# A change to a kernel

A Trainium2 kernel in raw Bass. Each change is traced through the code before it is run; then its result is given, and at the end why.

## The inputs

From the reference program:

~~~python
D_MODEL = 1024
BATCH = 1
SEQ = 256
DEPTH = 1
CHUNK = 64
MEM_LEN = 256
FOX_HEADS = 8
FOX_HEAD_DIM = 64
FOX_WIDTH = FOX_HEADS * FOX_HEAD_DIM
POOL_WIDTH = D_MODEL - FOX_WIDTH
POOL_WINDOWS = (2, 4, 8, 16)
POOL_GROUPS = len(POOL_WINDOWS)
POOL_GROUP_DIM = POOL_WIDTH // POOL_GROUPS
IN_COLS = 3 * FOX_WIDTH + POOL_WIDTH + FOX_HEADS
MEM_HEADS = 4
MEM_HEAD_DIM = 128
MEM_WIDTH = MEM_HEADS * MEM_HEAD_DIM
D_FF = ((-(-8 * D_MODEL // 3) + 255) // 256) * 256
Q_BLOCK = 128
EPS = 1e-6
DEPTH_2 = 2
N_A_LAYERS = DEPTH_2 // 2
N_B_LAYERS = DEPTH_2 - N_A_LAYERS
HEAD_DIM = 64
N_HEADS = D_MODEL // (2 * HEAD_DIM)
D_FF_2 = 2816
CONV_WIDTH = 3
NORM_EPS = 1e-6
_drawn_inputs = setup_inputs
def setup_inputs(seed=0):
    out = dict(first_inputs(seed))
    for name, value in second_inputs(seed + 1).items():
        if name != "x":
            out[name + "_2"] = value
    return out
def setup_inputs(seed=0):
    import zlib
    import numpy as np
    out = dict(_drawn_inputs(seed))
    spreads = {}
    factors = {'g_q_fox': 3.135,
     'g_k_fox': 3.151,
     'g_mem_q': 6.713,
     'g_mem_kv': 4.337,
     'g_q_mem': 6.553,
     'g_k_mem': 6.325,
     'g_ffn': 5.26,
     'kv_norm_g_2': 28.392,
     'attn_subln_g_2': 39.512,
     'norm_g_2': 6.601,
     'attn_lambda_2': 8.0}
    for name, (base, spread) in spreads.items():
        noise = np.random.default_rng([zlib.crc32(name.encode()), seed]).standard_normal(out[name].shape)
        drawn = base * np.exp(spread * noise) if base else spread * noise
        out[name] = __import__('jax').numpy.asarray(drawn.astype(out[name].dtype))
    for name, factor in factors.items():
        out[name] = (out[name] * factor).astype(out[name].dtype)
    return out
~~~

## The kernel

This version passes the check below. Parts that the changes do not touch are left out, as marked.

~~~python
import math
from contextlib import ExitStack
import numpy as np
import concourse.bass as bass
from concourse import mybir
F32 = mybir.dt.float32
F32R = mybir.dt.float32r
ALU = mybir.AluOpType
ACT = mybir.ActivationFunctionType
AX = mybir.AxisListType
P = 128
S = 256
# ... lines 13 to 15 left out
HALF = 512
FOX_H, FOX_DH = 8, 64
MEM_H, MEM_DH = 4, 128
DIFF_H, DIFF_DH = 8, 64
# ... lines 20 to 27 left out
U_FFN = (20, 53, 102, 135, 184)
# ... lines 29 to 44 left out
ST = {n: i for i, n in enumerate(["h0", "mem", "h1", "h2", "h3", "y0", "h4", "y1", "h5", "y2", "h6", "y3",
# ... lines 46 to 51 left out
G_MIX, G_MEMKV, G_MEMQ, G_FFN, G_KV, G_POOL, G_SUB, G_QF, G_KF, G_QM, G_KM = (
# ... lines 53 to 57 left out
def build(nc, a, out):
    lambda_init = 0.8 - 0.6 * math.exp(-0.3)
    SUB_M = 1.0 / (1.0 - lambda_init) ** 2
    slopes = [2.0 ** (-8.0 * (h + 1) / DIFF_H) for h in range(DIFF_H)]
    ctx = ExitStack()
    with ctx:
        def sb(name, shape, dt=F32):
            return ctx.enter_context(nc.sbuf_tensor(name, shape, dt))
        def sem(name):
            return ctx.enter_context(nc.semaphore(name))
# ... lines 68 to 74 left out
        Z = sb("Z", [P, TOKS, 4 * HALF])
        QT = sb("QT", [P, 8, S])
        KT = sb("KT", [P, 8, S])
# ... lines 78 to 82 left out
        ahi = sb("act_hi", [P, 2 * S], F32R)
        alo = sb("act_lo", [P, 2 * S], F32R)
# ... lines 85 to 90 left out
        gains = sb("gains", [P, 176])
        grow1 = sb("grow1", [P, P])
        grow2 = sb("grow2", [P, P])
        ident = sb("ident", [P, P])
# ... lines 95 to 106 stand in the diff
        wfhi = sb("wf_hi", [P, KD, FOX_H], F32R)
        wflo = sb("wf_lo", [P, KD, FOX_H], F32R)
        bf = sb("b_forget", [P, FOX_H])
        lamp = sb("lamp", [P, 4, DIFF_DH])
        lam4 = sb("lam4", [P, 4])
        SS = sb("row_squares", [P, len(ST), TOKS, 2])
        SV = sb("row_var", [P, len(ST), TOKS])
        RS = sb("row_rstd", [P, len(ST), TOKS])
# ... lines 115 to 123 left out
        nmax = sb("neg_max", [P, 32])
        lsum = sb("exp_sum", [P, 32])
        epsl = sb("eps_sum2", [P, 16])
        linv = sb("exp_inv", [P, 32])
        scores = [work[:, 384 * i:384 * i + 384] for i in range(4)]
# ... lines 129 to 134 left out
        qz_g = [QT[:, :, :].rearrange("p (c m) t -> p m c t", m=2),
# ... lines 136 to 140 left out
        kt_hi = KT[:, 4:8, :].rearrange("p c t -> p (c t)")
# ... lines 142 to 150 left out
        B = [ctx.enter_context(nc.psum_tensor(f"B{i}", [P, HALF], F32)) for i in range(6)]
        T = [ctx.enter_context(nc.psum_tensor(f"T{i}", [P, HALF], F32)) for i in range(2)]
        PAIR = [(B[0], B[1]), (B[2], B[3]), (B[4], B[5])]
        TURN = [T[0], T[1], B[4], B[5]]
        TURN_LATE = [T[0], T[1], B[2], B[3]]
        TURN_MEM = [T[1], B[5], B[4], B[2]]
# ... lines 157 to 162 left out
        MO0, MO1 = (B[2], B[3]), (B[0], B[1])
        MOP = ((MO0[0], MO1[0]), (MO0[1], MO1[1]))
        F0 = (B[3], B[0])
        AO = (PAIR[0], PAIR[2])
        w_loaded = [sem(f"w_loaded{s}") for s in range(RING)]
        w_hi, w_lo, w_used = sem("w_hi_written"), sem("w_lo_written"), sem("w_unit_used")
# ... lines 169 to 187 left out
        ht, ht_a, ht_d = sem("heads_turned"), sem("heads_T_bank0_out"), sem("heads_T_bank1_out")
# ... lines 189 to 194 left out
        mixed_ok, py_done = sem("pool_mixed"), sem("pool_product")
        mixed16_ok, pads16_ok = sem("widest_window_mixed"), sem("widest_window_pads_zero")
        at_s, at_m, at_x, at_e, at_r, at_c, at_v = (sem("scores_done"), sem("scores_masked"), sem("row_max_ready"),
                                                    sem("exp_done"), sem("probs_turned"), sem("probs_T_out"),
# ... lines 199 to 205 stand in the diff
        ao_t, ao_hi, ao_lo = sem("head_pair_turned"), sem("head_pair_T_hi_written"), sem("head_pair_T_lo_written")
        qz_ok = sem("query_halves_zeroed")
        lam_ok = sem("lambda_ready")
        gate_ok, act_ok, act_t, act_hi, act_lo = (sem("gate_ready"), sem("act_ready"), sem("act_turned"),
# ... lines 210 to 215 left out
        M_S, M_X, M_E, M_R = FOX_H, 2 * FOX_H, 2 * FOX_H, FOX_H
        D_S, D_X, D_E, D_R = M_S + MEM_H, M_X + MEM_H, M_E + 2 * MEM_H, M_R + MEM_H
        HT_QF, HT_KF, HT_KM, HT_QM, HT_KD, HT_QD = 0, 1, 2, 3, 4, 6
# ... lines 219 to 225 left out
        def _(sp):
            def load(u, slot, parts):
                if not (isinstance(u, int) and u < RING):
                    sp.wait_ge(w_lo, u - RING + 1)
                for dst, src in parts:
                    sp.dma_start(dst, src).then_inc(w_loaded[slot], 16)
            def k_unit(u, w, k0, col):
                v = w.rearrange("(k p) f -> p k f", p=P)
                r = raw[u % RING][:, :].rearrange("p (k c) -> p k c", k=4)
                load(u, u % RING, [(r[:, i:i + 2, :], v[:, k0 + i:k0 + i + 2, col:col + HALF]) for i in (0, 2)])
# ... lines 236 to 254 left out
            def k_groups(u0, w, cols):
                for g, col in enumerate(cols):
                    k_unit(u0 + 2 * g, w, 0, col)
                    k_unit(u0 + 2 * g + 1, w, 4, col)
# ... lines 259 to 288 left out
        def _(pool):
# ... lines 290 to 324 left out
            def windows():
                pool.wait_ge(pt_out, 2)
                pool.wait_ge(pads_ok, 3)
                for g, w in enumerate(WINDOWS[:3]):
                    src = poolT[g]
                    for level in range(g + 1):
                        d = 1 << level
                        dst = win[level % 2]
                        link(pool.tensor_tensor(dst[:, PAD:PAD + S], src[:, PAD:PAD + S], src[:, PAD - d:PAD + S - d],
                                                ALU.add))
                        src = dst
                    link(pool.tensor_scalar(wmean, src[:, PAD:PAD + S], 1.0 / w, 0.0, ALU.mult, ALU.add))
                    link(pool.tensor_tensor(wmean[:, 0:16], src[:, PAD:PAD + 16], cnt16[:, g, :], ALU.mult))
# ... lines 338 to 340 left out
            def rsqrt(dst, var, src, scale, eps, done):
                link(pool.tensor_scalar(var, src, scale, eps, ALU.mult, ALU.add))
                pool.tensor_tensor(dst, var, mhalf[:, 0:dst.shape[1]], ALU.pow).then_inc(done, 1)
            def row_stat(name):
                s = ST[name]
                for t in range(TOKS):
                    pool.wait_ge(ssq, 4 * s + 2 * t + 2)
                    v = SV[:, s, t:t + 1]
                    link(pool.tensor_scalar(v, SS[:, s, t, 0:1], SS[:, s, t, 1:2], MEAN[name] * EPS, ALU.add, ALU.add))
# ... lines 350 to 365 left out
            for t in range(TOKS):
                c = slice(t * MEM_H, t * MEM_H + MEM_H)
                pool.wait_ge(hn_sum, 3 + t + 1)
                link(pool.tensor_scalar(HV[:, 3, c], HS[:, 3, c], 1.0 / MEM_DH, EPS, ALU.mult, ALU.add))
# ... lines 370 to 380 left out
                pool.wait_ge(ev_d, EV_CIN + g + 1)
                pool.tensor_tensor(conv_places[g - 1], conv_places[g - 1], conv_places[g], ALU.mult).then_inc(conv_p, 1)
            row_stat("y1")
            post_gain(2, 0, 5)
# ... lines 385 to 402 stand in the diff
            pool.wait_ge(ht, 2 * HT_KD + 4)
            pool.wait_ge(rstd, 2 * ST["h7"] + 2)
            pool.memset(qz_g[1][DIFF_DH:P, 0], 0.0).then_inc(qz_ok, 1)
            pool.wait_ge(qz_ok, 5)
            pool.memset(qz_g[1][0:DIFF_DH, 1], 0.0).then_inc(qz_ok, 1)
            pool.wait_ge(qz_ok, 6)
            for p in range(4):
                c = slice(4 * p, 4 * p + 4)
                l0 = lsum[:, 8 * p:8 * p + 8].rearrange("p (h c t) -> p c t h", c=2, t=2)[:, 0]
                pool.wait_ge(at_e, D_E + 8 * (p + 1))
                e = epsl[:, c].rearrange("p (t h) -> p t h", t=2)
                link(pool.tensor_tensor(e, l0, l0, ALU.mult))
                pool.tensor_scalar(epsl[:, c], epsl[:, c], SUB_M * EPS, 0.0, ALU.mult, ALU.add).then_inc(eps_l, 1)
# ... lines 416 to 422 left out
        def _(act):
            act.dma_start(ident[:, :], a["c_ident"]).then_inc(in_id, 16)
# ... lines 425 to 427 left out
            def split(u, slot, n):
                act.wait_ge(w_loaded[slot], 32 * (n + 1))
                if not (isinstance(u, int) and u < RING):
                    act.wait_ge(w_used, u - RING + 1)
                act.activation(whi[slot][:, :], raw[slot][:, :], ACT.Copy).then_inc(w_hi, 1)
# ... lines 433 to 436 left out
            def turned_hi(name, gain_cols, t, k0=0, k1=KD):
                for k in range(k0, min(k1, CHUNKS[name])):
# ... lines 439 to 441 left out
                    act.activation(xhi[:, k, t * P:t * P + P], turn_banks(name)[k // 2][:, (k % 2) * P:(k % 2) * P + P], ACT.Copy,
                                   scale=gains[:, g:g + 1]).then_inc(xt_hi, 1)
            def tok_squares(stat, src, t, waits):
                for half in range(2):
# ... lines 446 to 449 left out
                    act.activation(junk[:, :], src(t, half), ACT.Square, scale=math.sqrt(MEAN[stat] / D),
                                   accum_out=SS[:, ST[stat], t, half:half + 1]).then_inc(ssq, 1)
# ... lines 452 to 454 left out
            def sum_squares(stat, reader, u_last, late_split=None, gain=0, pairs=PAIR):
# ... lines 456 to 460 left out
                tok_squares(stat, lambda t, half: pairs[half][t][:, :], 1, [(w_used, u_last + 1)] * 2)
# ... lines 462 to 467 left out
            def evac(e, u_last, dst, pair, stat):
                act.wait_ge(w_used, u_last + 1)
                act.wait_ge(rstd, 2 * ST[stat] + 1)
                act.activation(dst, pair[0][:, :], ACT.Copy, scale=RS[:, ST[stat], 0:1]).then_inc(ev_a, 1)
            def head_square(n, src, e):
# ... lines 473 to 476 left out
                act.activation(SQ[:, :].rearrange("p (t c) -> p t c", t=2), src, ACT.Square).then_inc(hn_sq, 1)
            def heads_out(n, dst, gain_col=None, scale=1.0, bank=T[0]):
                act.wait_ge(ht, 2 * n + 1)
                g = scale if gain_col is None else gains[:, gain_col:gain_col + 1]
                act.activation(dst, bank[:, :].rearrange("p (c t) -> p c t", c=2), ACT.Copy, scale=g)\
                    .then_inc(ht_a, 1)
            def mem_round_hi(r):
                t, k0 = r // 2, 4 * (r % 2)
                act.wait_ge(mem_t, r + 1)
                for j in range(4):
                    g = G_MEMKV + k0 + j
                    act.activation(yhi[:, k0 + j, t * P:t * P + P], T[1][:, j * P:j * P + P], ACT.Copy,
                                   scale=gains[:, g:g + 1]).then_inc(mem_hi, 1)
            def mem_squares(t):
                tok_squares("mem", lambda t, half: nat[:, t, half * HALF:half * HALF + HALF], t, [(in_mem[t], 16)] * 2)
            def fill_evac(g, dst, stat):
                act.wait_ge(fill_tok0, g + 1)
                act.wait_ge(rstd, 2 * ST[stat] + 1)
                act.activation(dst, FILL[0][:, :], ACT.Copy, scale=RS[:, ST[stat], 0:1]).then_inc(ev_a, 1)
            def fox_queries_out():
                act.wait_ge(ht, 2 * HT_QF + 1)
                act.wait_ge(qz_ok, 2)
                for m in range(2):
                    r = slice(m * FOX_DH, m * FOX_DH + FOX_DH)
                    ins = act.activation(qz_g[0][r, m, 0:2, :], T[0][r, :].rearrange("p (c t) -> p c t", c=2), ACT.Copy,
                                         scale=gains[r, G_QF:G_QF + 1])
                ins.then_inc(ht_a, 1)
            def probs_out(r0, i, cols, bank=None):
                act.wait_ge(at_r, r0 + i + 1)
                if i >= 2:
# ... lines 507 to 518 stand in the diff
                causal_exp(0, i, scores[i % 4])
            split_at(0)
            act.wait_ge(gain_ok, 2)
            turned_hi("x", lambda k: G_MIX + k, 0)
            split_at(1)
# ... lines 524 to 530 left out
            act.activation(wfhi[:, :, :], wf[:, :, :], ACT.Copy).then_inc(wf_hi_s, 1)
# ... lines 532 to 536 left out
            act.activation(fT[:, :], T[0][0:FOX_H, 0:S], ACT.Copy).then_inc(f_raw, 1)
            split_at(4, 5)
            act.wait_ge(f_out, 3)
            act.activation(fl[:, 2, :], fl[:, 1, :], ACT.Exp, scale=-1.0).then_inc(f_act, 1)
# ... lines 541 to 543 left out
            act.activation(fl[:, 3, :], fl[:, 2, :], ACT.Ln, bias=1.0).then_inc(f_act, 1)
# ... lines 545 to 552 left out
            act.activation(cT[:, :], B[3][0:CK, 0:S], ACT.Copy).then_inc(c_hi, 1)
            evac(EV_IN + 2, 5, Z[:, 0, 1536:2048], PAIR[2], "h0")
            heads_out(HT_KF, KT[:, 0:2, :], G_KF)
            split_at(8)
            fox_exp(0)
            for i in range(FOX_H):
# ... lines 559 to 578 left out
                elif i == 6:
                    act.wait_ge(py_done, 1)
                    act.wait_ge(w_used, U_IN + 8)
                    for g in range(4):
                        act.activation(xhi[:, 4 + g, :], B[g // 2][:, g % 2 * S:g % 2 * S + S], ACT.Copy,
                                       scale=gains[:, G_POOL + g:G_POOL + g + 1]).then_inc(pool_hi, 1)
# ... lines 585 to 595 left out
            def query_squares(t):
                act.wait_ge(*((w_used, U_MQ + 2) if t else (mq_tok0, 1)))
                act.wait_ge(rstd, 2 * ST["h1"] + t + 1)
                act.wait_ge(hn_sum, 3)
                act.activation(SQ[:, t * HALF:t * HALF + HALF], MQB[t][:, :], ACT.Square,
                               scale=RS[:, ST["h1"], t:t + 1]).then_inc(hn_sq, 1)
            def mem_exp(t, g):
                act.wait_ge(at_x, M_X + 2 * t + g + 1)
                for i in (2 * g, 2 * g + 1):
                    col = MEM_H * t + i
                    act.activation(mprobs[i][:, t * S:t * S + S], B[4 + g][:, i % 2 * S:i % 2 * S + S], ACT.Exp,
                                   bias=nmax[:, col:col + 1], accum_out=lsum[:, col:col + 1]).then_inc(at_e, 1)
            def mem_probs_out(t):
                if t:
                    act.wait_ge(at_v, FOX_H + 2)
                for g in range(2):
                    act.wait_ge(at_r, M_R + 2 * t + g + 1)
                    act.activation(pT[g][:, :], T[g][:, :], ACT.Copy).then_inc(at_c, 1)
# ... lines 614 to 625 left out
            act.activation(QT[:, 0:4, 0:P], T[0][:, :].rearrange("p (c t) -> p c t", c=4), ACT.Copy,
                           scale=gains[:, G_QM:G_QM + 1]).then_inc(ht_a, 1)
# ... lines 628 to 634 left out
            act.activation(memV[:, 0, :], MVB[0][:, :], ACT.Copy, scale=RS[:, ST["mem"], 0:1]).then_inc(ev_a, 1)
# ... lines 636 to 648 left out
            def kv_round_hi(r):
                t, k0 = r // 2, 4 * (r % 2)
                act.wait_ge(kv_t, r + 1)
                for j in range(4):
                    g = G_KV + k0 + j
                    ins = act.activation(yhi[:, k0 + j, t * P:t * P + P], T[1][:, j * P:j * P + P], ACT.Copy,
                                         scale=gains[:, g:g + 1])
                ins.then_inc(kv_hi, 1)
            def ffn(f, stat, reader, gain, k0=0, kv=False):
# ... lines 658 to 661 left out
                def gate_of(j, u, pair):
                    act.wait_ge(w_used, u + 1)
                    if not (isinstance(j, int) and j == 0 and f == 0):
                        act.wait_ge(act_ok, 2 * (FJ * f + j))
                    for t in range(TOKS):
                        act.activation(gate[:, t, :], pair[t][:, 0:256], ACT.Silu,
                                       scale=RS[:, ST[stat], t:t + 1]).then_inc(gate_ok, 1)
                def act_out(j, hi=ahi[:, :]):
                    act.wait_ge(act_t, FJ * f + j + 1)
                    act.activation(hi, T[0][:, :], ACT.Copy).then_inc(act_hi, 1)
# ... lines 672 to 702 left out
            def conv_u_out(p):
# ... lines 704 to 709 left out
                act.activation(uT[:, 2 * p % 4:2 * p % 4 + 2, 2:2 + S], u, ACT.Copy)
                for k in (2 * p, 2 * p + 1):
                    ins = act.activation(convx[:, k, :], u[:, k % 2, :], ACT.Copy,
                                         scale=gains[:, G_CONV + 16 + k:G_CONV + 17 + k])
                ins.then_inc(conv_u, 1)
            def conv_hi(p):
                act.wait_ge(conv_x, p + 1)
                act.wait_ge(w_used, U_CIN + 11 if p < 2 else U_CIN + 12)
                act.activation(xhi[:, 2 * p:2 * p + 2, :], convx[:, 2 * p:2 * p + 2, :], ACT.Copy).then_inc(xt_hi, 2)
# ... lines 719 to 740 left out
            sum_squares("y2", "ffn3", U_FFN[2] + 32)
            ffn(3, "h6", "ffn3", n2(1, 0), kv=True)
            sum_squares("y3", "q", U_FFN[3] + 32)
            def q_round_hi(j):
                act.wait_ge(q_t, j + 1)
                for c in range(2):
                    g = n2(1, 2) + 2 * j + c
                    ins = act.activation(xhi[:, 2 * j + c, :], T[j % 2][:, c * S:c * S + S], ACT.Copy,
                                         scale=gains[:, g:g + 1])
                ins.then_inc(q_hi, 1)
            def queries_out(g, bank):
                act.wait_ge(ht, 2 * (HT_QD + g) + 1)
# ... lines 753 to 760 stand in the diff
                h_squares("h7", "q", t)
            evac(EV_K, U_K + 1, k_nat[0][:, 0, :], PAIR[2], "h6")
            q_round_hi(0)
            q_round_hi(1)
# ... lines 765 to 769 left out
            heads_out(HT_KD, KT[:, 0:2, :], bank=B[4])
            split_at(U_V0)
            heads_out(HT_KD + 1, KT[:, 4:6, :])
# ... lines 773 to 778 left out
            def o_squares(p):
# ... lines 780 to 782 left out
                act.activation(osq[:, p % 2, :], B[p][:, :], ACT.Square).then_inc(hn_sq, 1)
            def heads_hi(p):
                act.wait_ge(ao_t, p + 1)
                act.activation(xhi[:, 2 * p:2 * p + 2, :], T[1][:, :].rearrange("p (c t) -> p c t", c=2), ACT.Copy,
                               scale=gains[:, G_SUB:G_SUB + 1]).then_inc(ao_hi, 1)
# ... lines 788 to 794 stand in the diff
            diff_exp(2)
            probs_out(D_R, 0, 384, T[0])
            diff_exp(3)
            split_at(U_V1 + 1)
            diff_exp(4)
# ... lines 800 to 835 left out
            sum_squares("y5", "out", U_FFN[4] + 32)
        @block.vector
        def _(dve):
# ... lines 839 to 871 left out
            def evac(e, u_last, dst, pair, stat):
                dve.wait_ge(w_used, u_last + 1)
# ... lines 874 to 885 left out
            def heads_out(n, dst, gain_col=None, scale=1.0, bank=T[1]):
                dve.wait_ge(ht, 2 * n + 2)
                g = scale if gain_col is None else gains[:, gain_col:gain_col + 1]
                dve.tensor_scalar(dst, bank[:, :].rearrange("p (c t) -> p c t", c=2), g, None, ALU.mult)\
                    .then_inc(ht_d, 1)
            def h_update(reader, u_last, t, pairs=PAIR):
                for half in range(2):
                    dve.wait_ge(*((w_used, u_last + 1) if t else (tok0_done, 2 * H_UP[reader] + half + 1)))
                    part = h[:, t, half * HALF:half * HALF + HALF]
                    dve.tensor_tensor(part, part, pairs[half][t][:, :], ALU.add).then_inc(h_up, 1)
            def post_update(b, stat, reader, t, pairs=PAIR):
# ... lines 897 to 906 left out
                for half in range(2):
                    c = slice(half * HALF, half * HALF + HALF)
                    dve.scalar_tensor_tensor(out=h[:, t, c], in0=tmp[:, half, :], scalar=RS[:, ST[stat], t:t + 1],
                                             in1=h[:, t, c], op0=ALU.mult, op1=ALU.add).then_inc(h_up, 1)
# ... lines 911 to 913 left out
            dve.memset(qz_g[0][FOX_DH:P, 0], 0.0).then_inc(qz_ok, 1)
            dve.memset(qz_g[0][0:FOX_DH, 1], 0.0).then_inc(qz_ok, 1)
# ... lines 916 to 926 left out
            def fill_evac(unit, dst, stat):
                dve.wait_ge(w_used, unit + 1)
                dve.wait_ge(rstd, 2 * ST[stat] + 2)
                dve.tensor_scalar(dst, FILL[1][:, :], RS[:, ST[stat], 1:2], None, ALU.mult).then_inc(ev_d, 1)
            def widest_window():
                src = poolT[3]
                for level in range(4):
                    d = 1 << level
                    dst = win16[level % 2]
                    link(dve.tensor_tensor(dst[:, PAD:PAD + S], src[:, PAD:PAD + S], src[:, PAD - d:PAD + S - d], ALU.add))
                    src = dst
                dve.scalar_tensor_tensor(out=mixT[:, 3, 16:S], in0=src[:, PAD + 16:PAD + S], scalar=1.0 / WINDOWS[3],
                                         in1=poolT[3][:, PAD + 16:PAD + S], op0=ALU.mult, op1=ALU.subtract)
# ... lines 940 to 945 stand in the diff
                    dve.tensor_reduce(nmax[:, col:col + 1], src[:, c0:c1], AX.X, ALU.max, negate=True)\
                        .then_inc(at_x, 1)
            def fox_max(i):
                dve.wait_ge(at_s, i + 1)
                if i >= 4:
                    dve.wait_ge(at_e, 2 * (i - 3))
                for t, c0, c1 in ((0, 0, 128), (1, 128, 384)):
                    dve.scalar_tensor_tensor(out=scores[i % 4][:, c0:c1], in0=B[i % 2][:, c0:c1],
                                             scalar=cn[:, t, i:i + 1], in1=foxmask[:, c0:c1], op0=ALU.add,
                                             op1=ALU.add).then_inc(at_m, 1)
                dve.wait_ge(at_m, 2 * i + 2)
                row_max(i, scores[i % 4])
# ... lines 958 to 971 left out
            for i in range(2):
                link(dve.tensor_tensor(work[:, 64 * i:64 * i + DIFF_DH], lamp[:, 2 * i, :], lamp[:, 2 * i + 1, :], ALU.mult))
                dve.reduce_sum(lam4[:, i:i + 1], work[:, 64 * i:64 * i + DIFF_DH], AX.X).then_inc(lam_ok, 1)
# ... lines 975 to 978 left out
            for t in range(TOKS):
                dve.scalar_tensor_tensor(out=f2[:, t, :], in0=T[1][:, 8 * t:8 * t + 8], scalar=RS[:, ST["h0"], t:t + 1],
                                         in1=bf[:, :], op0=ALU.mult, op1=ALU.add).then_inc(f_out, 1)
# ... lines 982 to 986 left out
            dve.scalar_tensor_tensor(out=lam4[:, 0:1], in0=lam4[:, 3:4], scalar=-lambda_init, in1=lam4[:, 2:3],
                                     op0=ALU.add, op1=ALU.subtract).then_inc(lam_ok, 1)
# ... lines 989 to 1007 left out
            dve.tensor_copy(cn[:, :, :], B[2][:, 0:16].rearrange("p (t c) -> p t c", t=2)).then_inc(c_out, 1)
            dve.wait_ge(c_hi, 1)
            low = slice(64, CK)
            dve.tensor_tensor(cT[low, :], B[3][low, 0:S], cT[low, :].bitcast(F32), ALU.subtract).then_inc(c_out, 1)
# ... lines 1012 to 1052 left out
            def values_out(e0, count, v0, heads, dh):
                dve.wait_ge(at_e, e0 + count)
# ... lines 1055 to 1072 left out
            def query_sum(t):
                c = slice(t * MEM_H, t * MEM_H + MEM_H)
                dve.wait_ge(hn_sq, 3 + t + 1)
                dve.tensor_reduce(HS[:, 3, c], SQ[:, t * HALF:t * HALF + HALF].rearrange("p (h d) -> p h d", d=MEM_DH),
                                  AX.X, ALU.add).then_inc(hn_sum, 1)
# ... lines 1078 to 1083 left out
            def mem_max(t, g):
                dve.wait_ge(at_s, M_S + 2 * t + g + 1)
                col = MEM_H * t + 2 * g
                dve.tensor_reduce(nmax[:, col:col + 2], B[4 + g][:, :].rearrange("p (h c) -> p h c", h=2), AX.X, ALU.max,
                                  negate=True).then_inc(at_x, 1)
            def mem_sums(t):
                c = slice(MEM_H * t, MEM_H * t + MEM_H)
                dve.wait_ge(at_e, M_E + MEM_H * t + MEM_H)
# ... lines 1092 to 1117 left out
            dve.wait_ge(w_used, U_MV1 + 1)
# ... lines 1119 to 1147 left out
            def ffn(f, stat, reader, gain, update=lambda t: None, late_split=None, kv=False):
# ... lines 1149 to 1158 left out
                def act_out(j, hi=ahi[:, :], lo=alo[:, :]):
                    dve.wait_ge(act_hi, FJ * f + j + 1)
                    dve.tensor_tensor(lo, T[0][:, :], hi.bitcast(F32), ALU.subtract).then_inc(act_lo, 1)
# ... lines 1162 to 1248 left out
                                                   op0=ALU.mult, op1=ALU.subtract)
                ins.then_inc(q_lo, 1)
            def queries_out(g, bank):
                dve.wait_ge(ht, 2 * (HT_QD + g) + 2)
# ... lines 1253 to 1260 stand in the diff
            split_at(U_K + 2, U_K + 3)
            evac(EV_K, U_K + 1, k_nat[0][:, 1, :], PAIR[2], "h6")
            q_round_lo(0)
            q_round_lo(1)
# ... lines 1265 to 1269 left out
            heads_out(HT_KD, KT[:, 2:4, :], bank=B[5])
            split_at(U_V0)
            heads_out(HT_KD + 1, KT[:, 6:8, :])
# ... lines 1273 to 1278 left out
            def combine(i):
                p0, p1 = probs[2 * i % 4], probs[(2 * i + 1) % 4]
                l0, l1 = slice(4 * i, 4 * i + 2), slice(4 * i + 2, 4 * i + 4)
                dve.wait_ge(at_e, D_E + 4 * i + 4)
                link(dve.reciprocal(linv[:, l1], lsum[:, l1]))
                link(dve.scalar_tensor_tensor(out=linv[:, l0], in0=lsum[:, l0], scalar=lam4[:, 0:1], in1=linv[:, l1],
                                              op0=ALU.mult, op1=ALU.mult))
                for t, c0, c1 in ((0, 0, 128), (1, 128, 384)):
                    dve.scalar_tensor_tensor(out=p0[:, c0:c1], in0=p1[:, c0:c1],
                                             scalar=linv[:, 4 * i + t:4 * i + t + 1], in1=p0[:, c0:c1],
                                             op0=ALU.mult, op1=ALU.add).then_inc(at_a, 1)
            def o_sum(p):
                c = slice(4 * p, 4 * p + 4)
                dve.wait_ge(hn_sq, HN_D + p + 1)
                link(dve.tensor_reduce(HS[:, 4, c], osq[:, p % 2, :].rearrange("p (h d) -> p h d", d=2 * DIFF_DH), AX.X,
                                       ALU.add))
                dve.wait_ge(eps_l, p + 1)
                dve.scalar_tensor_tensor(out=HV[:, 4, c], in0=HS[:, 4, c], scalar=SUB_M / (2 * DIFF_DH),
                                         in1=epsl[:, c], op0=ALU.mult, op1=ALU.add).then_inc(hn_sum, 1)
            def o_norm(p):
                dve.wait_ge(hn_r, HN_D + p + 1)
                r = HR[:, 4, 4 * p:4 * p + 4].rearrange("p (t h) -> p t h", t=TOKS).unsqueeze(3)
                dve.tensor_tensor(nat[:, :, p * S:p * S + S].rearrange("p t (h d) -> p t h d", d=P),
                                  B[p][:, :].rearrange("p (t h d) -> p t h d", t=TOKS, d=P),
                                  r.to_broadcast([P, TOKS, 2, P]), ALU.mult).then_inc(at_o, 1)
            def heads_lo(p):
                dve.wait_ge(ao_hi, p + 1)
                x = slice(2 * p, 2 * p + 2)
                dve.scalar_tensor_tensor(out=xlo[:, x, :], in0=T[1][:, :].rearrange("p (c t) -> p c t", c=2),
                                         scalar=gains[:, G_SUB:G_SUB + 1], in1=xhi[:, x, :].bitcast(F32),
                                         op0=ALU.mult, op1=ALU.subtract).then_inc(ao_lo, 1)
# ... lines 1310 to 1316 stand in the diff
            combine(0)
            diff_max(3)
            split_at(U_V1)
            diff_max(4)
# ... lines 1321 to 1363 left out
        def _(pe):
            def turn(name, t, j, src, waits):
# ... lines 1366 to 1379 left out
            def k_unit(u, banks, k0, hi=xhi, lo=xlo):
# ... lines 1381 to 1384 left out
                ins.then_inc(w_used, 1)
# ... lines 1386 to 1388 left out
            def first_group(u, name, banks, src, waits, halves=False, tok0=None, turned=False, turn_at=(5, 7)):
                for j in range(0 if turned else 2 if halves else 4):
                    turn(name, 0, j, src, waits)
                for t in range(TOKS):
                    for k in range(KD):
# ... lines 1394 to 1397 left out
                        if t and k % 4 == 3:
                            ins.then_inc(w_used, 1)
                        if tok0 and t == 0 and k == KD - 1:
                            ins.then_inc(tok0, 1)
                        if halves and t == 0 and k == 3:
                            turn(name, 0, 2, src, waits)
                            turn(name, 0, 3, src, waits)
                        if t == 0 and k in turn_at:
                            turn(name, 1, 2 * turn_at.index(k), src, waits)
                            turn(name, 1, 2 * turn_at.index(k) + 1, src, waits)
            def last_group(u, banks):
                for t in range(TOKS):
                    for k in range(KD):
# ... lines 1411 to 1413 left out
                        if t and k % 4 == 3:
                            ins.then_inc(w_used, 1)
# ... lines 1416 to 1422 left out
            def heads_turn(n, src, banks=T):
                for b in range(2):
                    for c in range(2):
                        for t in range(TOKS):
                            col = (2 * b + c) * P
# ... lines 1428 to 1430 left out
            def t_free_heads(n):
                pe.wait_ge(ht_a, n + 1)
# ... lines 1433 to 1441 left out
            def fill(n0, n1):
                for n in range(n0, n1):
# ... lines 1444 to 1456 left out
                    hi, lo = (yhi, ylo) if g else (xhi, xlo)
                    ins = product(FILL[t], u % RING, columns(k), k, t, k == 0, k == KD - 1, hi, lo)
                    if m % 8 == 7:
                        ins.then_inc(w_used, 1)
# ... lines 1461 to 1484 left out
            def pool_turn(b):
                for c in range(2):
                    for t in range(TOKS):
                        col = 1024 + (2 * b + c) * P
# ... lines 1489 to 1492 left out
            pe.transpose(T[0][:, 0:8], grow2[0:8, :], ident[0:8, 0:8]).then_inc(gain_T, 1)
# ... lines 1494 to 1518 left out
            ins.then_inc(w_used, 1)
# ... lines 1520 to 1549 left out
            for i in range(FOX_H):
# ... lines 1551 to 1561 left out
                pe.wait_ge(at_e, 2 * i + 2)
# ... lines 1563 to 1590 left out
            out_part(U_OUT, OUTP[0], 1, 4).then_inc(w_used, 1)
# ... lines 1592 to 1599 left out
            out_part(U_OUT + 1, OUTP[1], 1, 4).then_inc(w_used, 1)
# ... lines 1601 to 1608 left out
            out_part(U_OUT + 2, OUTP[0], 1, 0).then_inc(w_used, 1)
# ... lines 1610 to 1612 left out
            out_part(U_OUT + 3, OUTP[1], 1, 0).then_inc(w_used, 1)
# ... lines 1614 to 1617 left out
            def queries(t, k):
# ... lines 1619 to 1622 left out
                if t and k % 4 == 3:
                    ins.then_inc(w_used, 1)
# ... lines 1625 to 1635 left out
            def mem_turn(t):
                for g in range(2):
                    pe.wait_ge(at_e, M_E + MEM_H * t + 2 * g + 2)
# ... lines 1639 to 1660 left out
            def mem_out(t, half):
# ... lines 1662 to 1666 left out
                ins.then_inc(w_used if t else tok0_done, 1)
            def ffn0_first(t, k):
# ... lines 1669 to 1673 left out
                if t and k % 4 == 3:
                    ins.then_inc(w_used, 1)
# ... lines 1676 to 1682 left out
            mem_values_product(1, U_MV0, 0).then_inc(w_used, 1)
            for k in range(KD):
# ... lines 1685 to 1688 left out
                elif k == 5:
                    pe.wait_ge(ht_a, HT_QM + 1)
# ... lines 1691 to 1695 left out
            mem_values_product(1, U_MV1, 4).then_inc(w_used, 1)
# ... lines 1697 to 1731 left out
            def ffn(f, reader, waits, kv=False):
# ... lines 1733 to 1735 left out
                def up_unit(u, slot, k0):
# ... lines 1737 to 1740 left out
                    ins.then_inc(w_used, 1)
                def down(slot, t, half, first=False, last=False):
                    hi, lo = (last_hi, last_lo) if last else (ahi, alo)
# ... lines 1744 to 1768 left out
                def down_step(i, first):
# ... lines 1770 to 1773 left out
                    ins.then_inc(w_used, 1)
# ... lines 1775 to 1797 left out
                down(u % RING, 1, 1).then_inc(w_used, 1)
# ... lines 1799 to 1802 left out
                down(last % RING, 1, 1, last=True).then_inc(w_used, 1)
# ... lines 1804 to 1806 left out
            def conv_feed(p, is_b):
                if not is_b:
                    pe.wait_ge(conv_p, p // 2 + 1)
                    src = Z[:, :, 512:1024] if p < 2 else Z[:, :, 1536:2048]
                    if p >= 2:
                        pe.wait_ge(conv_x, p - 1)
                else:
                    evacuated(EV_CIN + (0 if p < 2 else 5))
                    src = Z[:, :, 0:512] if p < 2 else nat[:, :, 512:1024]
# ... lines 1816 to 1840 left out
            for k in range(KD):
# ... lines 1842 to 1847 left out
                if k % 4 == 3:
                    ins.then_inc(w_used, 1)
# ... lines 1850 to 1854 left out
            def q_round(j):
                if j >= 2:
                    pe.wait_ge(q_lo, j - 1)
                for k in (2 * j, 2 * j + 1):
                    for t in range(TOKS):
                        ins = pe.transpose(T[j % 2][:, (2 * (k % 2) + t) * P:(2 * (k % 2) + t) * P + P],
                                           h[:, t, k * P:k * P + P], ident[:, :])
                ins.then_inc(q_t, 1)
            def triples(u, banks, n0, n1, hi, lo):
                for n in range(n0, n1):
# ... lines 1865 to 1868 left out
                    ins = product(banks[t], (u + n // 8) % RING, columns(k), k, t, k == 0, k == KD - 1, hi, lo)
                    if m == 7:
                        ins.then_inc(w_used, 1)
            def out_heads(half, k, t):
                u = U_O + half + (0 if k < 4 else 2)
                ins = product(AO[half][t], u % RING, columns(k), k, t, k == 0, k == KD - 1)
                if k == KD - 1 or k == 3 and t:
                    ins.then_inc(w_used if t else tok0_done, 1)
            def heads_pair(p):
# ... lines 1878 to 1880 left out
                for c in range(2):
                    for t in range(TOKS):
                        ins = pe.transpose(T[1][:, (2 * c + t) * P:(2 * c + t) * P + P],
                                           nat[:, t, (2 * p + c) * P:(2 * p + c) * P + P], ident[:, :])
                ins.then_inc(ao_t, 1)
            def diff_scores(m):
                if m >= 2 * DIFF_H:
# ... lines 1888 to 1900 stand in the diff
                o = B[i // 2][:, :].rearrange("p (t h d) -> p t h d", t=TOKS, d=P)[:, :, i % 2, :]
                causal_values(i, o[:, 0], o[:, 1], VD[:, :, i * P:i * P + P])
            pe.wait_ge(kv_lo, 4)
            k_unit(U_K, PAIR[2], 0, yhi, ylo)
# ... lines 1905 to 1918 left out
            heads_turn(HT_KD + 1, k_nat[1])
            k_unit(U_Q0 + 1, PAIR[1], 4)
            k_unit(U_V0, PAIR[0], 0, yhi, ylo)
            evacuated(EV_Q0)
# ... lines 1923 to 1929 stand in the diff
            triples(U_Q1, PAIR[1], 0, 3, xhi, xlo)
            q_done, v_done = 3, 0
            def fill(i, part):
                nonlocal q_done, v_done
# ... lines 1934 to 1958 left out
                elif i == 7:
                    if part == 0:
                        pe.wait_ge(w_lo, U_O + 2)
                    pe.wait_ge(at_e, D_E + 30 + 2 * part)
                    for k in ((2, 3) if part else (0, 1)):
                        out_heads(1, k, 0)
            def turn_late_queries(b):
                for c in range(2):
                    for t in range(TOKS):
                        ins = pe.transpose(T[1][:, (2 * c + t) * P:(2 * c + t) * P + P],
                                           q_nat[1][:, t, (2 * b + c) * P:(2 * b + c) * P + P], ident[:, :])
                ins.then_inc(ht, 1)
            for i in range(DIFF_H):
# ... lines 1972 to 1975 left out
                elif i == 3:
                    pe.wait_ge(ht_a, HT_QD + 2)
# ... lines 1978 to 1983 left out
                if i == 4:
                    pe.wait_ge(ht_d, HT_QD + 2)
# ... lines 1986 to 2056 left out
~~~

## The check

Each version is built for the chip and then run in the instruction-level simulator with its race detector on. The run must end, and the outputs must be finite and agree with the reference within bounds. A version can fail by a data race, a semaphore race, a deadlock, NaN or inf, wrong values, a read of memory that it has not written, or a refusal by the build. The simulator fills memory that was never written with NaN and refuses most reads of bytes that still belong to an earlier tile.

## Change 1, to the kernel above

~~~diff
--- before.py
+++ after.py
@@ -95,12 +95,10 @@
         tri = sb("tri", [P, TOKS, S])
         foxmask = sb("foxmask", [P, 384])
         dist = sb("dist", [P, 384])
-        distr = sb("dist_rounded", [P, 384], F32R)
         CK = 64 + FOX_H
         SQ = tmp[:, :, :].rearrange("p t c -> p (t c)")
         sel = tmp[0:CK, :, :].rearrange("p t (h c) -> p (t h) c", c=P)
         selr = [t[0:CK, :].rearrange("p (h c) -> p h c", c=P) for t in (ahi, alo)]
-        slopeI = [t[:, :].rearrange("p (h c) -> p h c", c=P) for t in (ahi, alo)]
         cnt16 = sb("cnt16", [P, 4, 16])
         wpool = sb("wpool", [P, 4, P])
         wf = sb("wf", [P, KD, FOX_H])
@@ -199,7 +197,6 @@
                                                     sem("values_done"))
         at_o, at_a = sem("attention_out"), sem("diff_probs_ready")
         pads_ok = sem("pool_pads_zero")
-        alibi_ok = sem("alibi_ready")
         eps_l = sem("eps_sum2_ready")
         kv_t, kv_hi, kv_lo = sem("kv_chunks_turned"), sem("kv_T_hi_written"), sem("kv_T_lo_written")
         q_t, q_hi, q_lo = sem("q_chunks_turned"), sem("q_T_hi_written"), sem("q_T_lo_written")
@@ -385,18 +382,12 @@
             row_stat("h5")
             row_stat("y2")
             post_gain(3, 1, 1)
-            pool.tensor_copy(distr[:, :], dist[:, :]).then_inc(alibi_ok, 1)
             pool.wait_ge(w_used, U_COUT + 4)
-            pool.wait_ge(alibi_ok, 1)
             pool.memset(qz_g[0][DIFF_DH:P, 0], 0.0).then_inc(qz_ok, 1)
             pool.wait_ge(qz_ok, 3)
             pool.memset(qz_g[0][0:DIFF_DH, 1], 0.0).then_inc(qz_ok, 1)
             pool.wait_ge(qz_ok, 4)
             row_stat("h6")
-            pool.wait_ge(w_used, U_FFN[3] + 32)
-            for i in range(DIFF_H):
-                pool.tensor_scalar(slopeI[i // 4][:, i % 4, :], ident[:, :], slopes[i], 0.0, ALU.mult, ALU.add)\
-                    .then_inc(alibi_ok, 1)
             row_stat("y3")
             post_gain(4, 1, 3)
             row_stat("h7")
@@ -507,12 +498,12 @@
                     act.wait_ge(at_v, r0 + i - 1)
                 src = T[i % 2] if bank is None else bank
                 act.activation(pT[i % 2][:, 0:cols], src[:, 0:cols], ACT.Copy).then_inc(at_c, 1)
-            def causal_exp(x0, i, src):
+            def causal_exp(x0, i, src, sign=1.0):
                 act.wait_ge(at_x, x0 + 2 * i + 2)
                 for t, c0, c1 in ((0, 0, 128), (1, 128, 384)):
                     col = 2 * i + t
                     act.activation(probs[i % 4][:, c0:c1], src[:, c0:c1], ACT.Exp,
-                                   bias=nmax[:, col:col + 1], accum_out=lsum[:, col:col + 1]).then_inc(at_e, 1)
+                                   bias=nmax[:, col:col + 1], scale=sign, accum_out=lsum[:, col:col + 1]).then_inc(at_e, 1)
             def fox_exp(i):
                 if i >= 4:
                     act.wait_ge(at_r, i - 3)
@@ -753,8 +744,9 @@
                 act.wait_ge(qz_ok, 2 * g + 4)
                 for m in range(2):
                     r = slice(m * DIFF_DH, m * DIFF_DH + DIFF_DH)
-                    ins = act.activation(qz_g[g][r, m, 0:2, :], bank[r, :].rearrange("p (c t) -> p c t", c=2), ACT.Copy,
-                                         scale=DIFF_DH ** -0.5)
+                    for c in range(2):
+                        ins = act.activation(qz_g[g][r, m, c, :], bank[r, c * S:c * S + S], ACT.Copy,
+                                             scale=DIFF_DH ** -0.5 / slopes[4 * g + c])
                 ins.then_inc(ht_a, 1)
             split_at(U_K + 2, U_K + 3)
             for t in range(TOKS):
@@ -788,7 +780,7 @@
             def diff_exp(m):
                 if m >= 4:
                     act.wait_ge(at_r, D_R + m // 2 - 1)
-                causal_exp(D_X, m, B[4 + m % 2])
+                causal_exp(D_X, m, scores[m % 4], -1.0)
             diff_exp(0)
             diff_exp(1)
             split_at(U_V1)
@@ -940,6 +932,12 @@
                 link(dve.tensor_tensor(src[:, PAD:PAD + 16], src[:, PAD:PAD + 16], cnt16[:, 3, :], ALU.mult))
                 dve.tensor_tensor(mixT[:, 3, 0:16], src[:, PAD:PAD + 16], poolT[3][:, PAD:PAD + 16], ALU.subtract)\
                     .then_inc(mixed16_ok, 1)
+            def masked_max(i, src, mask, scale):
+                for t, c0, c1 in ((0, 0, 128), (1, 128, 384)):
+                    col = 2 * i + t
+                    dve.tensor_tensor_reduce(out=scores[i % 4][:, c0:c1], in0=src[:, c0:c1], in1=mask[:, c0:c1],
+                                             op0=ALU.add, op1=ALU.min, scale=scale, scalar=3.0e38,
+                                             accum_out=nmax[:, col:col + 1]).then_inc(at_x, 1)
             def row_max(i, src):
                 for t, c0, c1 in ((0, 0, 128), (1, 128, 384)):
                     col = 2 * i + t
@@ -1253,8 +1251,9 @@
                 dve.wait_ge(qz_ok, 2 * g + 4)
                 for m in range(2):
                     r = slice(m * DIFF_DH, m * DIFF_DH + DIFF_DH)
-                    ins = dve.tensor_scalar(qz_g[g][r, m, 2:4, :], bank[r, :].rearrange("p (c t) -> p c t", c=2),
-                                            DIFF_DH ** -0.5, None, ALU.mult)
+                    for c in (2, 3):
+                        ins = dve.tensor_scalar(qz_g[g][r, m, c, :], bank[r, (c - 2) * S:(c - 1) * S],
+                                                DIFF_DH ** -0.5 / slopes[4 * g + c], None, ALU.mult)
                 ins.then_inc(ht_d, 1)
             post_update(3, "y3", "q", 0)
             post_update(3, "y3", "q", 1)
@@ -1310,7 +1309,9 @@
             def diff_max(m):
                 if m < 2 * DIFF_H:
                     dve.wait_ge(at_s, D_S + m + 1)
-                    row_max(m, B[4 + m % 2])
+                    if m >= 4:
+                        dve.wait_ge(at_e, D_E + 2 * m - 6)
+                    masked_max(m, B[4 + m % 2], dist, -slopes[m // 2])
             diff_max(0)
             diff_max(1)
             diff_max(2)
@@ -1888,13 +1889,14 @@
                     return
                 c = m // 2
                 if m >= 2:
-                    pe.wait_ge(at_e, D_E + 2 * m - 2)
+                    pe.wait_ge(at_x, D_X + 2 * m - 2)
+                if m == DIFF_H:
+                    pe.wait_ge(qz_ok, 6)
+                    pe.wait_ge(ht_a, HT_QD + 2)
                 b = B[4 + m % 2]
                 q = qz_g[c // 4][:, m % 2, c % 4, :]
                 for t, lo, width in ((0, 0, P), (1, P, S)):
-                    pe.matmul(b[:, lo:lo + width], slopeI[c // 4][:, c % 4, :], distr[:, lo:lo + width], start=True,
-                              stop=False)
-                    ins = pe.matmul(b[:, lo:lo + width], q[:, t * P:t * P + P], KT[:, c, 0:width], start=False, stop=True)
+                    ins = pe.matmul(b[:, lo:lo + width], q[:, t * P:t * P + P], KT[:, c, 0:width], start=True, stop=True)
                 ins.then_inc(at_s, 1)
             def diff_values(i):
                 pe.wait_ge(at_c, D_R + i + 1)
@@ -1923,7 +1925,6 @@
             t_free_heads(HT_KD + 1)
             heads_turn(HT_QD, q_nat[0])
             k_unit(U_V0 + 1, PAIR[0], 4, yhi, ylo)
-            pe.wait_ge(alibi_ok, DIFF_H + 1)
             t_free_heads(HT_QD)
             diff_scores(0)
             diff_scores(1)
~~~

### Trace

1. The diff, in order.
 - `distr`, `slopeI` and semaphore `alibi_ok` go.
 - Pool loses the copy into `distr`, `wait_ge(alibi_ok, 1)`, `wait_ge(w_used, U_FFN[3] + 32)` and eight slope writes into `ahi`/`alo`.
 - `causal_exp` gains `sign`.
 - ACT and DVE `queries_out` scale per head by `DIFF_DH ** -0.5 / slopes[4 * g + c]`.
 - `diff_exp` reads `scores[m % 4]` with sign -1.0, not B[4 + m % 2].
 - `masked_max` is new; it writes `scores`, `nmax` and `at_x`.
 - `diff_max` gains a wait on `at_e` and calls `masked_max` with `dist`.
 - PE `diff_scores` waits on `at_x` instead of `at_e`, gains two waits at m = 8, and issues one matmul per part.
 - PE loses `wait_ge(alibi_ok, DIFF_H + 1)`.

2. Arithmetic. Before, the bank held slope·dist + 0.125·q·k. Now it holds 0.125·q·k/slope. `masked_max` adds `dist` and scales by `-slopes[m // 2]`, giving the negated score, and `op1=ALU.min` from 3.0e38 gives minus the row maximum. `row_max` with `negate=True` gave that same number. `causal_exp` then forms exp(-1·(-score) + nmax) = exp(score - max). This takes the scale to act before the reduction, as the argument names suggest; the Trainium skill does not describe this instruction. The sign is consistent, and fox keeps `sign=1.0`.

3. Is the slope index the same on both sides? m=0: c=0, `qz_g[0][:,0,0]`, slope 0. m=7: c=3, slope 3; DVE wrote c=3 with `slopes[3]` from columns 256:512. m=15: c=7, group 1, c%4=3, written with `slopes[4+3]`. Slopes are 2^-1 to 2^-8, so the division and multiplication are exact apart from the rounding of the sum with `dist`. At slope 1/256 a sum of a few thousand has an fp32 step near 2^-12, scaled back by 2^-8. At slope 1/2 the step is ordinary. So precision does not fall. Old slices `bank[r, :]` split as c=2 blocks of 256 are the new c·S:(c+1)·S and (c-2)·S:(c-1)·S. Indices agree.

4. Legality. `in0` is PSUM at partition 0 and `in1` SBUF; the Trainium skill's PSUM page permits one tensor input from PSUM. `out` is fp32 SBUF. `accum_out` is `nmax[:, col:col+1]`, col at most 31 of 32. The ACT slices start at partitions 0 and 64. Matmuls of 128 and 256 columns reach column 384 of a 512-column bank. Both parts now have `start=True`. The second clears written-bits for the bank but not the first part's data, and nothing accumulates later, so both parts survive.

5. Bank reuse. Could PE overwrite B[4] while it is read? The only reader is now `masked_max`. For m=2 PE waits `at_x` at D_X+2; max 0 increments twice, so D_X+2 means both parts of max 0. For m=8 it waits D_X+14: maxima 0 to 6. For m=15: D_X+28, maxima 0 to 13, covering B[5]'s m=13. `D_X = M_X + MEM_H` = 16+4, matching 16 fox and 4 memory increments, all from DVE. Each bank's previous reader has finished.

6. `scores` reuse. `scores[0]` is written by max 0 and again by max 4. DVE waits `at_e` at D_E+2·4-6 = D_E+2, the two increments of exp 0. m=8: D_E+10, exps 0 to 4. m=15: D_E+24, exps 0 to 11. The buffer is free each time. In the other direction exp m waits `at_x` at D_X+2m+2, attached to the instruction that writes `scores`, so data and statistic are both complete. The write-after-read is closed.

7. First use of the four buffers in this phase. They are slices of `work`, 1536 columns, last shown in use for fox scores and lambda products. The fox exps read them, and `values_out` and the memory phase wait `at_e` at or beyond those counts on DVE, which precedes this code. Lines 129 to 134, where other aliases of `work` may stand, are left out, so a conflict with another live view cannot be shown or excluded.

8. Did a PE `at_e` wait protect something else? `probs[m % 4]` reuse is held by `act.wait_ge(at_r, D_R + m // 2 - 1)`; at m=4 that is D_R+1, head 0 turned. `combine` waits its own `at_e` at D_E+4i+4. `out_heads(1, k, 0)` writes B[4] behind `at_e` at D_E+30, exp 14; exp 14 follows max 14, the last reader of B[4]. Those hold without the removed wait.

9. Removed `alibi_ok`. The copy and slope products have no consumer left: the printed readers were the deleted matmuls. Pool's `wait_ge(w_used, U_FFN[3] + 32)` guarded `ahi`/`alo`. Does anything behind it lean on that? `row_stat("y3")` waits `ssq` itself. The memset of `qz_g[1]` waits `ht` at 2·HT_KD+4, which PE increments after its FFN 3 work. The first `qz_g[0]` memset still waits `w_used` at U_COUT+4. `post_gain` has left-out lines, but its earlier calls stand without such a wait.

10. Does PE still see ready queries? Group 0: Pool raises `qz_ok` to 4, ACT and DVE wait 4, then raise `ht_a` and `ht_d`, and `t_free_heads(HT_QD)` stands directly before `diff_scores(0)`. Group 1 begins at m=8 with waits on `qz_ok` 6 and `ht_a` HT_QD+2. The loop already has `pe.wait_ge(ht_a, HT_QD + 2)` at i == 3. Pool's sixth increment depends on `ht` and the h7 statistic, both before this phase, and ACT's group-1 output itself waits for 6. For m=12 and up, DVE's half is behind `pe.wait_ge(ht_d, HT_QD + 2)` at i == 4. No added wait needs a score that it blocks.

11. Deadlock by the new DVE wait? DVE issues max 0, 1, 2, `combine(0)`, max 3, split, max 4. `combine(0)` already needs D_E+4, above max 4's D_E+2. Exps 0 and 1 need maxima 0 and 1 only, and PE needs only earlier maxima. For later heads max m asks for exp m-4, while the combine waits in the same stream ask for later exps than that. No cycle appears in the printed order.

12. Weighing: bank reuse, buffer reuse, sign, index and removed guards all close. The riskiest new access is DVE's write of `scores[m % 4]` against ACT's exp, closed by `dve.wait_ge(at_e, D_E + 2 * m - 6)`. What remains is an unseen alias of `work` and the builder's acceptance of the reducing instruction. The forecast is that the version passes.

Verdict before the run: it passes the check (chance of passing: 83 in 100).

### Result

The version passed the check. It also gave the right result on a Trainium2 chip.

## Why change 1 passed

A near version failed with a data race:

~~~text
RaceCondition: Single-core race (core 0)
READ(Z) without proper synchronization with prior op WRITE(Z) which is Activation instruction #637, but this READ is only synchronized with Activation instructions through #636.
Prior Instruction I-1918 : ACT Activation wait:S[query_halves_zeroed]>=6 out=[dt.float32@Z_set:[[4096, 64], [1, 256]]] in=[dt.float32@T1_set:[[512, 64], [1, 256]], 0, 4, 0] func=ActivationFunctionType.Copy 
[cut]
~~~

From that version to this one:

~~~diff
--- before.py
+++ after.py
@@ -1893,4 +1893,5 @@
                 if m == DIFF_H:
                     pe.wait_ge(qz_ok, 6)
+                    pe.wait_ge(ht_a, HT_QD + 2)
                 b = B[4 + m % 2]
                 q = qz_g[c // 4][:, m % 2, c % 4, :]
~~~

The weak place is the first read of the second query group. `queries_out(1, ...)` on ACT writes `qz_g[1]`, and `diff_scores(8)` on PE reads `qz_g[1][:, 0, 0, :]`.

Before the change, PE waited at m = 8 for `at_e` at D_E+14, the exps 0 to 6. ACT issues both the exps and the query copies, so that wait likely covered the copies too; their place in ACT's stream is not printed. The new wait, `at_x` at D_X+14, counts DVE maxima. Maximum 6 itself waits only for D_E+6, the exps 0 to 2.

`pe.wait_ge(qz_ok, 6)` proves Pool's zeroing, which ACT also waits for before it writes, so it cannot order ACT's copies. `pe.wait_ge(ht_a, HT_QD + 2)` does: its eighth increment hangs on the last of ACT's four copies.

The near version lacked that line. Its message names an ACT write into Z from T1 with a wait on `query_halves_zeroed` at 6, likely the first copy of group 1. The reader is not named, and is likely the m = 8 matmul. The same wait at `i == 3` stood in that version too; the race shows that it did not cover this read, so it likely came after it (the calls between are not printed). The deciding rule, that a read needs proper synchronization with the prior write, here by a wait that covers the writer's completion, comes from the message.

The trace in hindsight. The forecast was right. Step 10 decided it, by naming the wait on `ht_a` at HT_QD+2 at m = 8. It did not say that this wait replaces the order once given by `at_e`. Step 8 asked what else that wait protected, listed `probs` and B[4], and left out the group-1 queries. Step 12 then ranked the `scores` write as riskiest. Step 7 left aliases of `work` open; the pass settles that doubt for the simulator, and acceptance of `tensor_tensor_reduce` by the build. Step 11 rested on left-out calls for the later heads.

To carry over. When a wait is moved from one engine's semaphore to another's, list every earlier write of the first engine that the old count covered, and check that each reader still has a wait on it, at the first trip that reads a new buffer.
